# A change to a kernel

A Trainium2 kernel in Tile. Each change is traced through the code before it is run; then its result is given, and at the end why.

## The inputs

From the reference program:

~~~python
D_MODEL = 1024
BATCH = 1
SEQ = 512
DEPTH = 1
N_HEADS = 8
HEAD_DIM = 64
W_ATTN = N_HEADS * HEAD_DIM
C_CONF = D_MODEL // 2
CONF_WIDTH = 31
C_SC = D_MODEL // 2
SC_WIDTH = 3
N_BRANCH = 3
D_FF = ((8 * D_MODEL + 2) // 3 + 255) // 256 * 256
BLOCK_Q = 128
EPS = 1e-6
SPLIT_SIZES = (W_ATTN, W_ATTN, W_ATTN, C_CONF, C_CONF, C_SC, C_SC, C_SC, N_BRANCH * D_MODEL)
SPLIT_IDX = tuple(int(i) for i in np.cumsum(SPLIT_SIZES)[:-1])
N_IN = int(sum(SPLIT_SIZES))
kernel_name = "hybrid_stickbreak_conformer_shortconv_gated"
_drawn_inputs = setup_inputs
def setup_inputs(seed: int = 0) -> dict:
    key = jax.random.key(seed)
    ks = jax.random.split(key, 20)
    f32 = jnp.float32
    def nrm(k, shape, fan_in):
        return jax.random.normal(k, shape, f32) * (fan_in ** -0.5)
    def gain(k, shape):
        return 1.0 + 0.05 * jax.random.normal(k, shape, f32)
    def small(k, shape):
        return 0.02 * jax.random.normal(k, shape, f32)
    L = DEPTH
    return {
        "x": jax.random.normal(ks[0], (BATCH, SEQ, D_MODEL), f32),
        "mix_norm_g": gain(ks[1], (L, D_MODEL)),
        "w_in": nrm(ks[2], (L, D_MODEL, N_IN), D_MODEL),
        "q_norm_g": gain(ks[3], (L, HEAD_DIM)),
        "k_norm_g": gain(ks[4], (L, HEAD_DIM)),
        "w_attn_out": nrm(ks[5], (L, W_ATTN, D_MODEL), W_ATTN),
        "conf_dw_w": nrm(ks[6], (L, CONF_WIDTH, C_CONF), CONF_WIDTH),
        "conf_dw_b": small(ks[7], (L, C_CONF)),
        "conf_ln_g": gain(ks[8], (L, C_CONF)),
        "conf_ln_b": small(ks[9], (L, C_CONF)),
        "w_conf_out": nrm(ks[10], (L, C_CONF, D_MODEL), C_CONF),
        "sc_conv_w": nrm(ks[11], (L, SC_WIDTH, C_SC), SC_WIDTH),
        "w_sc_out": nrm(ks[12], (L, C_SC, D_MODEL), C_SC),
        "gate_b": small(ks[13], (L, N_BRANCH, D_MODEL)),
        "w_o": nrm(ks[14], (L, D_MODEL, D_MODEL), D_MODEL),
        "ffn_norm_g": gain(ks[15], (L, D_MODEL)),
        "w_ffn_in": nrm(ks[16], (L, D_MODEL, 2 * D_FF), D_MODEL),
        "w_ffn_out": nrm(ks[17], (L, D_FF, D_MODEL), D_FF),
    }
def setup_inputs(seed=0):
    import zlib
    import numpy as np
    out = dict(_drawn_inputs(seed))
    spreads = {}
    factors = {'q_norm_g': 6.522,
     'k_norm_g': 8.0,
     'conf_dw_b': 4.864,
     'conf_ln_g': 3.39,
     'conf_ln_b': 8.0,
     'gate_b': 8.0}
    for name, (base, spread) in spreads.items():
        noise = np.random.default_rng([zlib.crc32(name.encode()), seed]).standard_normal(out[name].shape)
        drawn = base * np.exp(spread * noise) if base else spread * noise
        out[name] = __import__('jax').numpy.asarray(drawn.astype(out[name].dtype))
    for name, factor in factors.items():
        out[name] = (out[name] * factor).astype(out[name].dtype)
    return out
~~~

## The kernel

This version passes the check below.

~~~python
from contextlib import ExitStack
import concourse.bass as bass
import concourse.tile as tile
from concourse import mybir
from concourse._compat import with_exitstack
from concourse.masks import make_identity
F32 = mybir.dt.float32
F32R = mybir.dt.float32r
AF = mybir.ActivationFunctionType
ALU = mybir.AluOpType
PSUM = bass.MemoryType.PSUM
P = 128
S = 512
D = 1024
KT = D // P
NT = S // P
NH = 8
DFF = 2816
EPS = 1e-6
CW = 31
SCW = 3
BIG = 1e30
CONV_AT = (0, 27, 27, 27)
LAG = 7
PRIO = 300
TICKS = (3, 3)
CT = 4
C_CONF = CT * P
@with_exitstack
def hybrid_layer(ctx, tc, x, mix_norm_g, w_in, q_norm_g, k_norm_g, w_attn_out, conf_dw_w,
                 conf_dw_b, conf_ln_g, conf_ln_b, w_conf_out, sc_conv_w, w_sc_out, gate_b,
                 w_o, ffn_norm_g, w_ffn_in, w_ffn_out, out):
    nc = tc.nc
    x, w_in, w_o = x[0], w_in[0], w_o[0]
    w_attn_out, w_conf_out, w_sc_out = w_attn_out[0], w_conf_out[0], w_sc_out[0]
    w_ffn_in, w_ffn_out, out = w_ffn_in[0], w_ffn_out[0], out[0]
    pool = lambda name, **kw: ctx.enter_context(tc.tile_pool(name=name, **kw))
    cst = pool("cst", bufs=1)
    sb = pool("sb", bufs=1)
    ps = pool("ps", bufs=1, space=PSUM)
    BUFS = {"raw": 3, "wh": 3, "wl": 3, "u": 16, "m": 18, "b": 8, "v": 2, "cf": 5, "c": 4, "t": 6,
            "s": 2, "a": 4, "l0": 2, "l1": 1, "l2": 1, "mm": 4, "z": 3, "o": 1}
    count = [0]
    def alloc(tag, shape=(P, S), dt=F32):
        count[0] += 1
        where = ps if tag in ("mm", "z", "o") else sb
        return where.tile(list(shape), dt, tag=tag, name=f"{tag}_{count[0]}", bufs=BUFS[tag])
    def psum(tag="mm"):
        return alloc(tag)
    def tmp(dt=F32, shape=(P, S)):
        return alloc("t", shape, dt)
    def table(ins):
        tc.stamp_issue_order_token(ins.ins, "table")
    def exp_log():
        table(nc.scalar.preload_act_table_set("natural_log_exp_and_others"))
    def act(o, i, f, **kw):
        table(nc.scalar.activation(o, i, f, **kw))
    def split_to(hi, lo, src, copy=None):
        (copy or nc.scalar.copy)(hi, src)
        nc.vector.tensor_sub(lo, src, hi.bitcast(F32))
    def split(src, tag):
        hi, lo = alloc(tag, dt=F32R), alloc(tag, dt=F32R)
        split_to(hi, lo, src)
        return hi, lo
    def mm(o, lhsT, rhs, start, stop):
        nc.tensor.matmul(o, lhsT, rhs, start=start, stop=stop, skip_group_check=True)
    def mm3(o, a, b, start, stop):
        mm(o, a[0], b[0], start, False)
        mm(o, a[0], b[1], False, False)
        mm(o, a[1], b[0], False, stop)
    queue, later = [], []
    def defer(steps, fn):
        later.append([steps, fn])
    def tick(n=1):
        while n and (queue or later):
            if queue:
                try:
                    took = next(queue[0])
                except StopIteration:
                    queue.pop(0)
                    continue
            n -= 1
            for item in list(later):
                item[0] -= 1
                if item[0] <= 0 or not queue:
                    later.remove(item)
                    item[1]()
    def drain():
        while queue or later:
            tick()
    def call(fn):
        fn()
        return
        yield
    def raw(src, kt, width):
        with tc.high_priority():
            t = alloc("raw", (P, kt, width))
            nc.sync.dma_start(t, src.rearrange("(k p) n -> p k n", p=P))
        return t
    def wsplit(src):
        kt, n = src.shape[1], src.shape[2]
        with tc.high_priority():
            hi, lo = alloc("wh", (P, kt, n), F32R), alloc("wl", (P, kt, n), F32R)
            split_to(hi, lo, src)
        return hi, lo
    def unit(src, j, a, done):
        src, a = src(), a()
        w = wsplit(src[:, :, j * P:(j + 1) * P])
        kt = src.shape[1]
        o = psum()
        for k in range(kt):
            mm3(o, (w[0][:, k, :], w[1][:, k, :]), a[k], k == 0, k == kt - 1)
            if k == kt - 1:
                done(o)
            yield
    def once(fn):
        box = []
        def get():
            if not box:
                box.append(fn())
            return box[0]
        return get
    def in_raw(col, w=None):
        return once(lambda: raw((w_in if w is None else w)[:, col:col + 2 * P], KT, 2 * P))
    ctx.enter_context(tc.manual_schedule(engines={mybir.EngineType.PE}))
    def load_x(tag):
        t = []
        for i in range(NT):
            t.append([alloc(tag) for _ in range(2)])
            for n in range(2):
                nc.sync.dma_start(t[i][n], x[i * P:(i + 1) * P, n * S:(n + 1) * S])
        return t
    def xblock(t, i, f):
        return t[i][f // 4][:, f % 4 * P:(f % 4 + 1) * P]
    with tc.high_priority(offset=1000000):
        xt = load_x("m")
    rows_w = alloc("s", (P, P))
    rows = alloc("s", (P, P))
    rows_g = cst.tile([KT, P], F32, name="rows_g")
    nc.scalar.dma_start(rows_g, mix_norm_g[0].rearrange("(k p) -> k p", p=P))
    at = {}
    r = 0
    for name, src, n in (("dw_b", conf_dw_b[0], CT),
                         ("ln_g", conf_ln_g[0], CT), ("ln_b", conf_ln_b[0], CT),
                         ("sc_w", sc_conv_w[0].rearrange("t c -> (t c)"), SCW * CT),
                         ("gate_b", gate_b[0].rearrange("t c -> (t c)"), 3 * KT),
                         ("ffn_g", ffn_norm_g[0], KT)):
        nc.sync.dma_start(rows[r:r + n, :], src.rearrange("(k p) -> k p", p=P))
        at[name] = r
        r += n
    for name, src in (("q_g", q_norm_g), ("k_g", k_norm_g)):
        for h in range(2):
            nc.sync.dma_start(rows[r:r + 1, h * 64:(h + 1) * 64], src)
        at[name] = r
        r += 1
    nr = r
    nw = CW * CT
    nc.sync.dma_start(rows_w[:nw, :], conf_dw_w[0].rearrange("t (c p) -> (t c) p", p=P))
    ident_f = alloc("c", (P, P))
    make_identity(nc, ident_f)
    identr = cst.tile([P, P], F32R, name="identr")
    nc.gpsimd.tensor_copy(identr, ident_f)
    ident = identr.bitcast(F32)
    big_ident = cst.tile([P, P], F32R, name="big_ident")
    nc.gpsimd.tensor_scalar_mul(big_ident, ident_f, BIG)
    eps = cst.tile([P, 1], F32, name="eps")
    nc.gpsimd.memset(eps, EPS)
    cols = cst.tile([P, nr], F32, name="cols")
    cols_w = cst.tile([P, nw], F32, name="cols_w")
    cols_g = cst.tile([P, KT], F32, name="cols_g")
    def transpose_rows(dst, src, n):
        pt = psum("o")
        nc.tensor.transpose(pt[:, :n], src[:n, :], ident[:n, :n])
        nc.vector.tensor_copy(dst, pt[:, :n])
    def col(name, i=0):
        return cols[:, at[name] + i:at[name] + i + 1]
    def const(name, fill):
        t = cst.tile([P, P], F32R, name=name)
        f = tmp(shape=(P, P))
        fill(f)
        nc.gpsimd.tensor_copy(t, f)
        return t
    def filled(v):
        return lambda f: nc.gpsimd.memset(f, v)
    def below(v):
        def fill(f):
            nc.gpsimd.memset(f, v)
            nc.gpsimd.affine_select(f, f, [[-1, P]], ALU.is_ge, 0.0, base=0, channel_multiplier=1)
        return fill
    def heads(f):
        nc.gpsimd.memset(f, 0.0)
        for h in range(2):
            nc.gpsimd.memset(f[h * 64:(h + 1) * 64, h * 64:(h + 1) * 64], 1.0 / 64)
    def rsqrt(y, m, w):
        t, s = w
        act(t, m, AF.Ln, bias=eps)
        act(y, t, AF.Exp, scale=-0.5)
        nc.scalar.activation(s, y, AF.Square)
        nc.vector.scalar_tensor_tensor(t, m, eps, s, ALU.add, ALU.mult)
        nc.vector.tensor_scalar(t, t, -0.5, 1.5, ALU.mult, ALU.add)
        nc.vector.tensor_mul(y, y, t)
    exp_log()
    transpose_rows(cols_g, rows_g, KT)
    uT = [(alloc("u", dt=F32R), alloc("u", dt=F32R)) for _ in range(KT)]
    pts = [psum(tag) for tag in ["mm"] * 4 + ["z"] * 3 + ["o"]]
    with tc.high_priority(offset=1000000):
        for t in range(NT):
            st = cst.tile([P, 4], F32, name=f"st{t}")
            for n in range(2):
                junk = tmp()
                nc.scalar.activation(junk, xt[t][n], AF.Square, accum_out=st[:, n:n + 1],
                                     scale=1.0 / 32)
            nc.vector.tensor_add(st[:, 0:1], st[:, 0:1], st[:, 1:2])
            rsqrt(st[:, 1:2], st[:, 0:1], (st[:, 2:3], st[:, 3:4]))
            for n in range(2):
                nc.vector.tensor_scalar_mul(xt[t][n], xt[t][n], st[:, 1:2])
            for f in range(KT):
                nc.tensor.transpose(pts[f][:, t * P:(t + 1) * P], xblock(xt, t, f), ident)
        for f in range(KT):
            hi, lo = uT[f]
            g = cols_g[:, f:f + 1]
            nc.scalar.activation(hi, pts[f], AF.Copy, scale=g)
            nc.vector.scalar_tensor_tensor(lo, pts[f], g, hi.bitcast(F32), ALU.mult, ALU.subtract)
    U = lambda: uT
    neg_tri = const("neg_tri", below(-1.0))
    neg_ones = const("neg_ones", filled(-1.0))
    head_mean = const("head_mean", heads)
    cf = []
    marks = []
    def cf_gate(p):
        t = alloc("cf", (P, CW - 1 + S))
        nc.gpsimd.memset(t[:, :CW - 1], 0.0)
        act(t[:, CW - 1:], p, AF.Sigmoid)
        cf.append(t)
    def cf_val(i):
        def done(p):
            marks.append(nc.vector.tensor_mul(cf[i][:, CW - 1:], p, cf[i][:, CW - 1:]))
        return done
    cfg, cfv = [[in_raw(c + i * P) for i in (0, 2)] for c in (2048, 1536)]
    gates = [unit(cfg[i // 2], i % 2, U, cf_gate) for i in range(CT)]
    vals = [unit(cfv[i // 2], i % 2, U, cf_val(i)) for i in range(CT)]
    queue += gates[:2] + vals[:2] + gates[2:]
    tick(1)
    tick(19)
    transpose_rows(cols, rows, nr)
    q_g8 = cst.tile([P, 1], F32, name="q_g8")
    nc.vector.tensor_scalar_mul(q_g8, col("q_g"), 0.125)
    transpose_rows(cols_w, rows_w, nw)
    drain()
    own, other = [(0, 64), (64, 128)], [(64, 128), (0, 64)]
    pairs = [[[], []] for _ in range(NH // 2)]
    def head_norm(g, done):
        def start(p):
            q, sq, sh, sl = tmp(), tmp(), tmp(F32R), tmp(F32R)
            with tc.high_priority(offset=PRIO):
                nc.scalar.activation(sq, p, AF.Square)
                split_to(sh, sl, sq, nc.vector.tensor_copy)
            nc.scalar.activation(q, p, AF.Copy, scale=g)
            def mean():
                m = psum()
                mm(m, head_mean, sh, True, False)
                mm(m, head_mean, sl, False, True)
                y = tmp()
                with tc.high_priority(offset=PRIO):
                    rsqrt(y, m, (sq, tmp()))
                    nc.vector.tensor_mul(y, q, y)
                done(y)
            defer(LAG, mean)
        return start
    def queries(p):
        def done(q):
            for e in range(2):
                a, b = own[e], other[e]
                t1, t2 = alloc("m", dt=F32R), alloc("m", dt=F32R)
                src = q[a[0]:a[1], :]
                hi = t1[a[0]:a[1], :]
                nc.scalar.copy(hi, src)
                nc.scalar.copy(t1[b[0]:b[1], :], src)
                nc.vector.tensor_sub(t2[a[0]:a[1], :], src, hi.bitcast(F32))
                nc.vector.tensor_sub(t2[b[0]:b[1], :], src, hi.bitcast(F32))
                pairs[p][e] += [t1, t2]
        return head_norm(q_g8, done)
    def keys(p):
        def done(kk):
            for e in range(2):
                a, b = own[e], other[e]
                t1 = alloc("m", dt=F32R)
                src = kk[a[0]:a[1], :]
                hi = t1[a[0]:a[1], :]
                nc.scalar.copy(hi, src)
                nc.vector.tensor_sub(t1[b[0]:b[1], :], src, hi.bitcast(F32))
                pairs[p][e].append(t1)
        return head_norm(col("k_g"), done)
    vT = []
    def values():
        o = [psum(tag) for tag in ("z", "z", "z", "o")]
        for kk in range(0, KT, 4):
            t = raw(w_in[kk * P:(kk + 4) * P, 1024:1536], 4, S)
            for k2 in range(0, 4, 2):
                w = wsplit(t[:, k2:k2 + 2, :])
                for k1 in range(2):
                    k = kk + k2 + k1
                    for i in range(NT):
                        a = [u[:, i * P:(i + 1) * P] for u in uT[k]]
                        mm3(o[i], a, (w[0][:, k1, :], w[1][:, k1, :]), k == 0, k == KT - 1)
                        if k == KT - 1:
                            if not vT:
                                vT.extend(alloc("v", (P, 2, NH, 2, 64), F32R) for _ in range(2))
                            hv = vT[i // 2][:, i % 2]
                            split_to(hv[:, :, 0, :], hv[:, :, 1, :],
                                     o[i].rearrange("p (h d) -> p h d", h=NH))
                        yield
    GROUPS = ((3, 2), (1,), (0,))
    def attend(h, oT):
        e, pr = h % 2, h // 2
        q1, q2, k2 = pairs[pr][e]
        L = {}
        po = []
        st = {}
        def spans(g):
            c = 0
            for k in GROUPS[g]:
                yield k, slice(c, c + S - k * P), k * P
                c += S - k * P
        def scores(g):
            z = psum("z")
            n = sum(S - k * P for k in GROUPS[g])
            for i, (k, w, c) in enumerate(spans(g)):
                ks = k2[:, c:c + P]
                mm(z[:, w], ks, q1[:, c:], i == 0, False)
                mm(z[:, w.start:w.start + P], big_ident, neg_tri, False, False)
                mm(z[:, w], ks, q2[:, c:], False, True)
            t = alloc("s")[:, :n]
            z = z[:, :n]
            nc.scalar.activation(t, z, AF.Abs)
            act(t, t, AF.Exp, scale=-1.0)
            act(t, t, AF.Ln, bias=1.0)
            marks.append(nc.vector.scalar_tensor_tensor(t, z, 0.0, t, ALU.max, ALU.add))
            l = alloc(f"l{g}", (P, 2, n), F32R)
            split_to(l[:, 0, :], l[:, 1, :], t, nc.vector.tensor_copy)
            for k, w, c in spans(g):
                L[k] = l[:, :, w]
            st[g] = z, t
        def weights(g):
            z, t = st[g]
            for k, w, c in spans(g):
                for j in range(NT - 1, k, -1):
                    for part in range(2):
                        mm(z[:, w.start + j * P - c:w.stop], neg_ones, L[j][:, part, :], False,
                           False)
                for part in range(2):
                    mm(z[:, w], neg_tri, L[k][:, part, :], False, part == 1)
            act(t, z, AF.Exp)
            n = t.shape[1]
            ah, al = alloc("a", dt=F32R)[:, :n], alloc("a", dt=F32R)[:, :n]
            split_to(ah, al, t)
            st[g] = ah, al
        def mix(g):
            if g == 0:
                po.append(psum("o"))
            ah, al = st[g]
            for k, w, c in spans(g):
                hl = vT[k // 2][:, k % 2, h].rearrange("p i d -> p (i d)")
                mm(po[0][:, c:], hl, ah[:, w], k == NT - 1, False)
                mm(po[0][:, c:], hl, al[:, w], False, k == 0)
            if g == len(GROUPS) - 1:
                a, b = 64 * e, 64 * e + 64
                o = tmp()
                nc.scalar.copy(o[0:64, :], po[0][64:128, :])
                nc.vector.tensor_add(o[a:b, :], po[0][0:64, :], o[0:64, :])
                split_to(oT[0][a:b, :], oT[1][a:b, :], o[a:b, :])
        return scores, weights, mix
    hc = []
    def conv(y, pad, width, w, b):
        if b is None:
            nc.vector.tensor_scalar_mul(y, pad[:, :S], w(0))
        else:
            nc.vector.tensor_scalar(y, pad[:, :S], w(0), b, ALU.mult, ALU.add)
        for n in range(1, width):
            nc.vector.scalar_tensor_tensor(y, pad[:, n:n + S], w(n), y, ALU.mult, ALU.add)
        return y
    def short_conv(i):
        cg, ys = {}, {}
        def gate(j):
            def done(p):
                cg[j] = alloc("c")
                nc.scalar.copy(cg[j], p)
            return done
        def value(j):
            def done(p):
                pad = alloc("c", (P, SCW - 1 + S))
                nc.gpsimd.memset(pad[:, :SCW - 1], 0.0)
                nc.vector.tensor_mul(pad[:, SCW - 1:], p, cg[j])
                ys[j] = conv(alloc("c"), pad, SCW, lambda n: col("sc_w", n * CT + i + j), None)
            return done
        def last(j):
            def done(p):
                nc.vector.tensor_mul(ys[j], p, ys[j])
                hc.append(split(ys[j], "m"))
            return done
        for c, f in ((3584, gate), (2560, value), (3072, last)):
            t = in_raw(c + i * P)
            for j in range(2):
                yield unit(t, j, U, f(j))
    exp_log()
    merged = {}
    mT = []
    def branch(g, w, a, last=False):
        for f4 in range(0, KT, 4):
            wy = once(lambda f4=f4: raw(w[:, f4 * P:(f4 + 4) * P], CT, 4 * P))
            for f2 in range(f4, f4 + 4, 2):
                wg = in_raw(4096 + g * D + f2 * P)
                for j in range(2):
                    f = f2 + j
                    s = []
                    def gate(p, f=f, s=s):
                        s.append(tmp())
                        act(s[0], p, AF.Sigmoid, bias=col("gate_b", g * KT + f))
                    def product(y, f=f, s=s):
                        if f not in merged:
                            if f % 4 == 0:
                                merged["tile"] = alloc("v", (P, 4, S))
                            merged[f] = merged["tile"][:, f % 4, :]
                            nc.vector.tensor_mul(merged[f], y, s[0])
                        else:
                            nc.vector.tensor_mul(s[0], y, s[0])
                            nc.vector.tensor_add(merged[f], merged[f], s[0])
                        if last:
                            mT.append(split(merged[f], "m" if f < 4 else "b"))
                    yield unit(wg, j, U, gate)
                    yield unit(wy, f - f4, a, product)
    def query(p):
        return unit(once(lambda: raw(w_in[:, p * P:(p + 1) * P], KT, P)), 0, U, queries(p))
    def key(p):
        return unit(once(lambda: raw(w_in[:, 512 + p * P:512 + (p + 1) * P], KT, P)), 0, U, keys(p))
    queue += [query(0), key(0), values()]
    drain()
    oT = [(alloc("b", dt=F32R), alloc("b", dt=F32R)) for _ in range(NH // 2)]
    sc = list(short_conv(0))
    queue += [query(1), key(1), query(2), sc[0], key(2), sc[1], query(3), sc[2], key(3)]
    queue += sc[3:] + vals[2:]
    queue += short_conv(2)
    queue += branch(2, w_sc_out, lambda: hc)
    steps = []
    NG = len(GROUPS)
    for i in range(NH * NG + 2):
        if i < NH * NG:
            h, g = divmod(i, NG)
            if g == 0:
                head = attend(h, oT[h // 2])
            steps.append((head, g))
            with tc.high_priority(offset=PRIO):
                head[0](g)
        tick(TICKS[0])
        if 0 < i <= NH * NG:
            hd, g = steps[i - 1]
            with tc.high_priority(offset=PRIO):
                hd[1](g)
        tick(TICKS[1] if i < NH * NG else 8)
        if i > 1:
            hd, g = steps[i - 2]
            with tc.high_priority(offset=PRIO):
                hd[2](g)
    acc = []
    for i in range(CT):
        with tc.issue_after(marks[CONV_AT[i]].ins):
            acc.append(conv(alloc("cf"), cf[i], CW,
                            lambda n: cols_w[:, n * CT + i:n * CT + i + 1], col("dw_b", i)))
    def mean(t, n):
        h, l = tmp(F32R), tmp(F32R)
        nc.scalar.activation(h, t, AF.Copy, scale=-1.0 / n)
        nc.vector.scalar_tensor_tensor(l, t, -1.0 / n, h.bitcast(F32), ALU.mult, ALU.subtract)
        m = psum("z")
        def go():
            mm(m, neg_ones, h, True, False)
            mm(m, neg_ones, l, False, True)
        return m, go
    hb = []
    def conf_mean_start():
        t = tmp()
        nc.vector.tensor_add(t, acc[0], acc[1])
        for i in range(2, CT):
            nc.vector.tensor_add(t, t, acc[i])
        m, go = mean(t, C_CONF)
        def after():
            go()
            conf_var(m)
        defer(8, after)
    def conf_var(m):
        for i in range(CT):
            nc.vector.tensor_sub(acc[i], acc[i], m)
        t = tmp()
        nc.scalar.activation(t, acc[0], AF.Square)
        for i in range(1, CT):
            s = tmp()
            nc.scalar.activation(s, acc[i], AF.Square)
            nc.vector.tensor_add(t, t, s)
        v, go = mean(t, C_CONF)
        def after():
            go()
            conf_swish(v)
        defer(16, after)
    def conf_swish(v):
        exp_log()
        y = tmp()
        rsqrt(y, v, (tmp(), tmp()))
        for i in range(CT):
            nc.vector.tensor_mul(acc[i], acc[i], y)
            nc.vector.tensor_scalar(acc[i], acc[i], col("ln_g", i), col("ln_b", i), ALU.mult,
                                    ALU.add)
            s = tmp()
            act(s, acc[i], AF.Sigmoid)
            nc.vector.tensor_mul(acc[i], acc[i], s)
            hb.append(split(acc[i], "m"))
    bra = list(branch(0, w_attn_out, lambda: oT))
    queue += bra[:8] + [call(conf_mean_start)] + bra[8:]
    queue += branch(1, w_conf_out, lambda: hb, last=True)
    drain()
    def rows_product(w, cs, a, banks, done, lag=0):
        n = len(a)
        o = [psum(tag) for tag in banks]
        for k0 in range(0, n, 4):
            kn = min(4, n - k0)
            wt = raw(w[k0 * P:(k0 + kn) * P, cs], kn, S)
            ws = [wsplit(wt[:, i:min(i + 2, kn), :]) for i in range(0, kn, 2)]
            order = [(k, i) for k in range(kn) for i in range(NT)]
            if k0 + kn == n:
                order = [(k, i) for i in range(NT) for k in range(kn)]
            for k, i in order:
                u = [part[:, i * P:(i + 1) * P] for part in a[k0 + k]]
                part = ws[k // 2]
                mm3(o[i], u, (part[0][:, k % 2, :], part[1][:, k % 2, :]), k0 + k == 0,
                    k0 + k == n - 1)
                if k0 + k == n - 1:
                    done(i, o[i])
                yield
    BANKS = (("mm",) * 4, ("z", "z", "z", "o"))
    x1 = []
    for n in range(2):
        t = alloc("v", (P, NT, S))
        nc.sync.dma_start(t, x[:, n * S:(n + 1) * S].rearrange("(t p) f -> p t f", p=P))
        x1.append(t)
    u2 = []
    sumsq = alloc("cf")
    def turn(f):
        pt = psum()
        for t in range(NT):
            nc.tensor.transpose(pt[:, t * P:(t + 1) * P],
                                x1[f // 4][:, t, f % 4 * P:(f % 4 + 1) * P], ident)
        hi, lo = alloc("u", dt=F32R), alloc("u", dt=F32R)
        g = col("ffn_g", f)
        nc.scalar.activation(hi, pt, AF.Copy, scale=g)
        nc.vector.scalar_tensor_tensor(lo, pt, g, hi.bitcast(F32), ALU.mult, ALU.subtract)
        u2.append((hi, lo))
        s = tmp() if f else sumsq
        nc.scalar.activation(s, pt, AF.Square)
        if f:
            nc.gpsimd.tensor_add(sumsq, sumsq, s)
    for n in range(2):
        def add(i, o, n=n):
            nc.vector.tensor_add(x1[n][:, i, :], o, x1[n][:, i, :])
        queue.append(rows_product(w_o, slice(n * S, (n + 1) * S), mT, BANKS[n], add))
        if n == 1:
            tick(4)
            for f in range(4):
                turn(f)
                tick(4)
        drain()
    rstd = []
    def second_norm():
        m, go = mean(sumsq, D)
        def after():
            go()
            exp_log()
            rstd.append(alloc("cf"))
            rsqrt(rstd[0], m, (alloc("cf"), alloc("cf")))
        defer(8, after)
    half = DFF // P // 2
    later_h = []
    def ffn_in(c, h):
        for j0 in range(0, half, 2):
            n = min(2, half - j0)
            b = (c * half + j0) * P
            wg, wu = [once(lambda o=o, b=b, n=n: raw(w_ffn_in[:, o + b:o + b + n * P], KT, n * P))
                      for o in (0, DFF)]
            for j in range(n):
                pg = []
                def up(pu, pg=pg):
                    def fn():
                        g, u = tmp(), tmp()
                        nc.vector.tensor_mul(g, pg[0], rstd[0])
                        act(g, g, AF.Silu)
                        nc.vector.tensor_mul(u, pu, rstd[0])
                        nc.vector.tensor_mul(g, g, u)
                        h.append(split(g, "m" if len(h) < 9 else "b"))
                    if rstd:
                        fn()
                    else:
                        defer(9, fn)
                yield unit(wg, j, lambda: u2, pg.append)
                yield unit(wu, j, lambda: u2, up)
    for c in range(2):
        h = []
        queue.extend(ffn_in(c, h))
        if c == 0:
            tick(4)
            for f in range(4, KT):
                turn(f)
            tick(1)
            second_norm()
        drain()
        for n in range(2):
            cs = slice(n * S, (n + 1) * S)
            def add(i, o, n=n, cs=cs, c=c):
                if c == 0:
                    nc.vector.tensor_add(x1[n][:, i, :], o, x1[n][:, i, :])
                else:
                    y = tmp()
                    nc.vector.tensor_add(y, o, x1[n][:, i, :])
                    nc.scalar.dma_start(out[i * P:(i + 1) * P, cs], y)
            queue.append(rows_product(w_ffn_out[c * half * P:(c + 1) * half * P], cs, h, BANKS[n],
                                      add))
            drain()
_INS = ["x", "mix_norm_g", "w_in", "q_norm_g", "k_norm_g", "w_attn_out", "conf_dw_w", "conf_dw_b",
        "conf_ln_g", "conf_ln_b", "w_conf_out", "sc_conv_w", "w_sc_out", "gate_b", "w_o",
        "ffn_norm_g", "w_ffn_in", "w_ffn_out"]
_OUTS = [((1, 512, 1024), "float32")]
def kernel(**inputs):
    import numpy as _np
    import concourse.bacc as _bacc
    import concourse.tile as _tile
    from concourse import mybir as _mybir
    from concourse.bass_utils import run_bass_kernel_spmd as _run
    nc = _bacc.Bacc("TRN2", target_bir_lowering=False, num_devices=1)
    arrays, args = {}, []
    for name in _INS:
        a = _np.ascontiguousarray(inputs[name])
        arrays[f"in_{name}_dram"] = a
        args.append(nc.dram_tensor(f"in_{name}_dram", a.shape, _mybir.dt.from_np(a.dtype),
                                   kind="ExternalInput").ap())
    for i, (shape, dtype) in enumerate(_OUTS):
        dt = _mybir.dt.from_np(_np.dtype(dtype))
        args.append(nc.dram_tensor(f"out_{i}_dram", shape, dt, kind="ExternalOutput").ap())
    with _tile.TileContext(nc) as tc:
        hybrid_layer(tc, *args)
    r = _run(nc, [arrays], core_ids=[0])
    got = tuple(r.results[0][f"out_{i}_dram"] for i in range(len(_OUTS)))
    return got[0]
~~~

## The check

Each version is built for the chip and then run in the instruction-level simulator with its race detector on. The run must end, and the outputs must be finite and agree with the reference within bounds. A version can fail by a data race, a semaphore race, a deadlock, NaN or inf, wrong values, a read of memory that it has not written, or a refusal by the build. The simulator fills memory that was never written with NaN and refuses most reads of bytes that still belong to an earlier tile. Tile gives a tile its slot at its first write; tiles of one tag take their slots in the order in which the code first writes them, while other ready work may be reordered; a deadlock over slots is found when the kernel is built. The race detector takes semaphore waits and drains, with what follows from them, as order. Queue order serves between TensorE's matmuls and transposes, except in the row-tile case below; on another engine it does not order a compute instruction's write after an earlier compute instruction's read, whatever the distance. It also counts as data races, when nothing orders them, two engines on one PSUM bank and 32-partition quadrant, reads included; two matmuls from different row tiles of one tiling mode into one bank and quadrant; and two Pool instructions in which different Q7 cores both read or both write the same 16 partitions, the cores being counted from each operand's start partition. A wait on an engine's compute instruction covers its earlier compute instructions. Most reads of SBUF or PSUM bytes last written under another tensor's name are refused, padding included.

## Change 1, to the kernel above

~~~diff
--- before.py
+++ after.py
@@ -20,10 +20,11 @@
 CW = 31
 SCW = 3
 BIG = 1e30
-CONV_AT = (0, 27, 27, 27)
+CONV_AT = (0, 24, 25, 26)
 LAG = 7
 PRIO = 300
-TICKS = (3, 3)
+TICKS = (3, 3, 0)
+LAGS = (2, 1)
 CT = 4
 C_CONF = CT * P
 @with_exitstack
@@ -38,8 +39,8 @@
     cst = pool("cst", bufs=1)
     sb = pool("sb", bufs=1)
     ps = pool("ps", bufs=1, space=PSUM)
-    BUFS = {"raw": 3, "wh": 3, "wl": 3, "u": 16, "m": 18, "b": 8, "v": 2, "cf": 5, "c": 4, "t": 6,
-            "s": 2, "a": 4, "l0": 2, "l1": 1, "l2": 1, "mm": 4, "z": 3, "o": 1}
+    BUFS = {"raw": 3, "wh": 3, "wl": 3, "u": 16, "m": 16, "b": 8, "v": 2, "cf": 5, "c": 4, "t": 5,
+            "s": 3, "a": 4, "l0": 2, "l1": 2, "l2": 1, "mm": 3, "z": 4, "o": 1}
     count = [0]
     def alloc(tag, shape=(P, S), dt=F32):
         count[0] += 1
@@ -202,7 +203,7 @@
     exp_log()
     transpose_rows(cols_g, rows_g, KT)
     uT = [(alloc("u", dt=F32R), alloc("u", dt=F32R)) for _ in range(KT)]
-    pts = [psum(tag) for tag in ["mm"] * 4 + ["z"] * 3 + ["o"]]
+    pts = [psum(tag) for tag in ["mm"] * 3 + ["z"] * 4 + ["o"]]
     with tc.high_priority(offset=1000000):
         for t in range(NT):
             st = cst.tile([P, 4], F32, name=f"st{t}")
@@ -293,7 +294,7 @@
         return head_norm(col("k_g"), done)
     vT = []
     def values():
-        o = [psum(tag) for tag in ("z", "z", "z", "o")]
+        o = [psum("z") for _ in range(NT)]
         for kk in range(0, KT, 4):
             t = raw(w_in[kk * P:(kk + 4) * P, 1024:1536], 4, S)
             for k2 in range(0, 4, 2):
@@ -437,30 +438,22 @@
     drain()
     oT = [(alloc("b", dt=F32R), alloc("b", dt=F32R)) for _ in range(NH // 2)]
     sc = list(short_conv(0))
-    queue += [query(1), key(1), query(2), sc[0], key(2), sc[1], query(3), sc[2], key(3)]
-    queue += sc[3:] + vals[2:]
-    queue += short_conv(2)
+    sc += list(short_conv(2))
+    queue += [query(1), sc[0], key(1), sc[1], sc[2], query(2), key(2), query(3), sc[3], key(3)]
+    queue += sc[4:6] + vals[2:] + sc[6:]
     queue += branch(2, w_sc_out, lambda: hc)
-    steps = []
+    heads_ = []
     NG = len(GROUPS)
-    for i in range(NH * NG + 2):
-        if i < NH * NG:
-            h, g = divmod(i, NG)
-            if g == 0:
-                head = attend(h, oT[h // 2])
-            steps.append((head, g))
-            with tc.high_priority(offset=PRIO):
-                head[0](g)
-        tick(TICKS[0])
-        if 0 < i <= NH * NG:
-            hd, g = steps[i - 1]
-            with tc.high_priority(offset=PRIO):
-                hd[1](g)
-        tick(TICKS[1] if i < NH * NG else 8)
-        if i > 1:
-            hd, g = steps[i - 2]
-            with tc.high_priority(offset=PRIO):
-                hd[2](g)
+    for i in range(NH * NG + LAGS[0] + LAGS[1]):
+        for lag, stage, ticks in ((0, 0, TICKS[0]), (LAGS[0], 1, TICKS[1]),
+                                  (LAGS[0] + LAGS[1], 2, TICKS[2])):
+            if lag <= i < NH * NG + lag:
+                h, g = divmod(i - lag, NG)
+                if stage == 0 and g == 0:
+                    heads_.append(attend(h, oT[h // 2]))
+                with tc.high_priority(offset=PRIO):
+                    heads_[h][stage](g)
+            tick(ticks)
     acc = []
     for i in range(CT):
         with tc.issue_after(marks[CONV_AT[i]].ins):
@@ -534,7 +527,7 @@
                 if k0 + k == n - 1:
                     done(i, o[i])
                 yield
-    BANKS = (("mm",) * 4, ("z", "z", "z", "o"))
+    BANKS = (("z",) * 4, ("mm", "mm", "mm", "o"))
     x1 = []
     for n in range(2):
         t = alloc("v", (P, NT, S))
@@ -592,7 +585,7 @@
                         act(g, g, AF.Silu)
                         nc.vector.tensor_mul(u, pu, rstd[0])
                         nc.vector.tensor_mul(g, g, u)
-                        h.append(split(g, "m" if len(h) < 9 else "b"))
+                        h.append(split(g, "m" if len(h) < 8 else "b"))
                     if rstd:
                         fn()
                     else:
~~~

### Trace

1. The diff, hunk by hunk.
 - `CONV_AT` becomes (0, 24, 25, 26), `TICKS` gets a third value of 0, and `LAGS = (2, 1)` is new.
 - `BUFS`: m 18→16, t 6→5, s 2→3, l1 1→2; in PSUM, mm 4→3 and z 3→4, with o still 1.
 - `pts` is drawn from three mm, four z and one o.
 - `values()` takes four z tiles instead of three z and the o.
 - The queue order of queries, keys and short-conv units changes. The attention loop now runs weights two steps after scores, and mix one step after that.
 - `BANKS` becomes four z for n=0, and mm, mm, mm, o for n=1.
 - FFN `h` tiles go to "m" for the first 8 and then to "b".

2. Space. PSUM holds 3+4+1 = 8 banks, which is all eight. In SBUF m gives back 4096 B and t 2048 B, while s takes 2048 B and l1 takes 2·384·4 = 3072 B. The net is 1024 B less.

3. First phase. `pts` needs eight live banks, and `transpose_rows(cols_g, ...)` uses "o" before them with its copy emitted first. `values()` needs four z after `pts` were evacuated into `uT`. The pending `mean` of key(0) takes "mm". Both fit.

4. Are the pairs complete when `attend` unpacks `q1, q2, k2 = pairs[pr][e]`? Each iteration ticks 3+3+0 = 6, and a unit takes 8 ticks. The queue gives query(1) 1–8, sc[0] 9–16, key(1) 17–24, sc[1] and sc[2] to 40, query(2) 41–48, key(2) 49–56, query(3) 57–64, sc[3] 65–72, key(3) 73–80. A `defer(7)` made in tick T fires in tick T+6. So key(1) lands at 30, key(2) at 62 and key(3) at 86. Pair 1 is wanted at i=6 (36 ticks), pair 2 at i=12 (72) and pair 3 at i=18 (108). All three are in time, and each query lands before its key.

5. Attention slots. At scores(i), z tiles i, i-1 and i-2 are live: 3 of 4. The same three "s" tiles are live: 3 of 3, and tile i-3 had its last read in weights one iteration earlier. For l0, head h is written at 3h and last read at 3h+4; the third tile comes at 3h+6, so two slots serve. For l1, the write at 3h+1 is last read by weights at 3h+4, after scores(3h+4) has written the next one, so two are needed and two exist. For l2, the write at 3h+2 is read at 3h+4 and the next write is at 3h+5. For "a", weights(i-2) and mix(i-3) overlap with two pairs: 4 of 4. "o" spans mix g=0 to g=2 and nothing else in the loop takes it.

6. Tag "m" with 16. At tick 96 the live tiles are head 5's half of pair 2 (3), pair 3 (6) and two `hc` splits (4), 13 of 16. The next `hc` comes at tick 152, after pair 2's last scores at i=17 (tick 102). In branch 1, `hb` holds 8 and `mT[0..3]` 8, exactly 16. FFN needs 8·2 = 16 in m and 3·2 = 6 in b, of 8. It fits.

7. Tag "t" with 5. `head_norm` holds q, sq, sh, sl through its delay, and a mix `o` may join: 5. In `mean`, sh and sl are finished before y and the extra tile are written. The windows (8–14, 24–30, 48–54, 56–62, 64–70, 80–86) do not overlap. The conformer part peaks at t, h, l plus a branch gate: 4.

8. Marks and the convolution. `marks` receives 4 from `cf_val` and 24 from scores, so indices 24 to 26 exist. vals[2:] occupy ticks 97–112, inside the loop's 27·6 = 162 ticks, so `cf[2]` and `cf[3]` are written before their convolutions. The `call(conf_mean_start)` lies after 160 ticks of units and the 96 ticks of branch 2, so it is not reached before `acc` is filled.

9. Tag "mm" with 3 in the queue. A unit's `o` and one `mean` tile make 2. In FFN c=0 the unit's bank and one `turn` bank make 2; later `pg[0]` and the wu unit make 2. `second_norm` is called after tick 5 and fires at tick 13, before `up` at tick 16, so no third bank is held.

10. The output projection. For n=0, `BANKS[0]` is four z and no `turn` runs. For n=1 the generator does `o = [psum(tag) for tag in banks]` with mm, mm, mm, o. Then `tick(4)` runs (k=0, i=0..3), whose `mm3(..., k0 + k == 0, ...)` first-writes all four tiles. All three mm slots are now occupied.

11. Next comes `turn(0)`: `pt = psum()`, tag "mm", a fourth mm tile, first written by `nc.tensor.transpose(pt[:, ...])`. Can a slot be free? o[0..2] are released only after `done(i, o[i])`, whose `tensor_add` reads them. `len(mT)` is 8, so k0=0 covers ticks 1–16 and k0=4 covers 17–32 with i outermost. The first `done` is at tick 20. The four `turn` calls sit at ticks 4, 8, 12 and 16, all before it.

12. Could the closing matmuls overtake the transposes? `tc.manual_schedule(engines={mybir.EngineType.PE})` is entered before all of this. Its body is not printed, but its name and the hand-interleaved ticks indicate that TensorE instructions stay in traced order. The transpose of `turn(0)` waits for an mm slot, that slot waits for an add, the add waits for matmuls up to tick 20, and these stand behind the transpose. That is a cycle. In the version before, the n=1 pass used z, z, z, o, leaving every mm bank to `turn`; the swap of `BANKS` removed that.

13. Weighing. Everything in attention fits, some of it exactly (s, a, m, t and l1 among them). The cycle in step 12 is over PSUM slots and independent of timing, so the build's slot allocation should meet it before any simulation. The forecast is a deadlock. What remains open is whether the scheduler lets TensorE depart from traced order.

Verdict before the run: it deadlocks (chance of passing: 4 in 100).

### Result

The version deadlocked.

~~~text
DeadlockException: Deadlock detected!
Tile wh_694_3973 (needed by I-3975, InstTensorCopy from kernel.py::60) is waiting for a slot of tag 'wh' of pool 'sb' (bufs=3); all of that tag's slots are held by wh_672_3865, wh_674_3869, wh_692_3969.
Tile mm_676_3885 (needed by I-3886, InstMatmult from kernel.py::541) is waiting for a slot of tag 'mm' of pool 'ps' (bufs=3); all of that tag's slots are held by mm_667_3859, mm_668_3860, mm_669_3861.
Tile raw_740_4234 (needed by I-4235, InstDMACopy from kernel.py::99) is waiting for a slot of tag 'raw' of pool 'sb' (bufs=3); all of that tag's slots are held by raw_691_3967, raw_696_4029, raw_719_4113.
If the tiles on a line above must be live at the same time, raise bufs= for their tag or give some of them another tag.
  line 637, in kernel: with _tile.TileContext(nc) as tc:
~~~

## Trying a fix

Steps 10 to 12 found this: mm_676_3885 is the first `turn` tile, wanted by I-3886, and mm_667_3859, mm_668_3860, mm_669_3861 are `o[0..2]` of the n=1 pass. The `wh` and `raw` lines follow from it. That pass must leave `mm` free.

~~~diff
--- before.py
+++ after.py
@@ -528,5 +528,5 @@
                     done(i, o[i])
                 yield
-    BANKS = (("z",) * 4, ("mm", "mm", "mm", "o"))
+    BANKS = (("mm", "mm", "mm", "o"), ("z",) * 4)
     x1 = []
     for n in range(2):
~~~

The n=0 pass now takes three mm and the o, and its adds release them behind matmuls that precede every `turn`. The n=1 pass takes four z, so `turn` has three mm slots. Both FFN output passes start after `drain()`, and the `mean` z tiles are finished by then. Bank and SBUF counts stay the same. The residual risk is a fault in the later FFN or a race in the attention loop that the build stopped short of showing. Chance of passing: 88 in 100.

The patched version passed the check.

The run confirms that the exchanged `BANKS` lists remove the deadlock and that the reworked attention loop gives values within bounds; the patched version was not run on a chip. The patch cures the fault by the choice of banks alone. It gives up only the bank order that the change chose for the two passes; `LAGS`, the new `TICKS` and `BUFS` stay. The code shows no other `rows_product` pass with a `turn` inside it; the last four `turn` calls fall inside an FFN `unit`, which holds one mm bank.

## Why change 1 failed

What decides is slot lifetime against TensorE's traced order: a tile that TensorE first writes inside a product cannot take a slot whose release needs a matmul traced later. The lifetimes come from the code and the check's description; that order rests on `manual_schedule`, whose body is not printed. Before the change the n=1 pass drew on z and o, so `turn` found the mm banks free.

The trace in hindsight. Steps 10 to 12 decided it. The recount agrees: `turn` at ticks 4, 8, 12 and 16, first `done` at tick 20, 162 loop ticks, marks indices up to 27, 1024 B less SBUF. Step 12 rested on the unprinted body of `manual_schedule`; the deadlock bears out its reading that TensorE keeps traced order there. The failing build made no program, so it left the values and races of the attention loop untested. The patched version keeps the attention, "m" and "t" counts of steps 4 to 7 and passed, which bears out that the slots suffice.

To carry over. When PSUM tags are rebalanced or a product's bank list is swapped, count, for each helper traced inside that product on an in-order TensorE, whether its tag still has a slot beyond those held by outputs whose evacuation comes later in the trace.
